# A change to a kernel

A Trainium2 kernel in Tile. Each change is traced through the code before it is run; then its result is given, and at the end why.

## The reference

~~~python
import math
import jax, jax.numpy as jnp
from jax import lax
import numpy as np
D_MODEL = 1024
BATCH = 1
SEQ = 1024
DEPTH = 1
CHUNK = 64
MIX_WIDTH = D_MODEL
RET_WIDTH = MIX_WIDTH // 2
CONV_WIDTH_CH = MIX_WIDTH - RET_WIDTH
RET_HEADS = 4
RET_HEAD_DIM = RET_WIDTH // RET_HEADS
CONV_GROUPS = 4
CONV_K = 3
D_FF = 2816
ROPE_BASE = 10000.0
N_IN_COLS = 4 * RET_WIDTH + 3 * CONV_WIDTH_CH
N_ADA = 6
EPS = 1e-6
kernel_name = 'hybrid_retention_shortconv_convffn_adaln'
def rms_norm(x, g):
    xf = x.astype(jnp.float32)
    y = xf * lax.rsqrt(jnp.mean(xf * xf, axis=-1, keepdims=True) + EPS)
    return (y * g.astype(jnp.float32)).astype(x.dtype)
def modulate(h, shift, scale):
    return h * (1.0 + scale[:, None, :]) + shift[:, None, :]
def causal_dwconv(x, w, b):
    ch = x.shape[-1]
    y = lax.conv_general_dilated(
        x, w[:, None, :].astype(x.dtype), window_strides=(1,),
        padding=[(CONV_K - 1, 0)], dimension_numbers=('NWC', 'WIO', 'NWC'),
        feature_group_count=ch)
    return y + b.astype(x.dtype)
def rotary(x, positions):
    dh = x.shape[-1]
    inv_freq = ROPE_BASE ** (-jnp.arange(0, dh, 2, dtype=jnp.float32) / dh)
    ang = positions.astype(jnp.float32)[..., None] * inv_freq
    cos = jnp.cos(ang)[:, :, None, :].astype(x.dtype)
    sin = jnp.sin(ang)[:, :, None, :].astype(x.dtype)
    x1, x2 = jnp.split(x, 2, axis=-1)
    return jnp.concatenate([x1 * cos - x2 * sin, x2 * cos + x1 * sin], axis=-1)
def chunk_retention(q, k, v, log_gamma):
    b, s, h, dk = q.shape
    dv = v.shape[-1]
    n = s // CHUNK
    q = q.reshape(b, n, CHUNK, h, dk).astype(jnp.float32) * (dk ** -0.5)
    k = k.reshape(b, n, CHUNK, h, dk).astype(jnp.float32)
    v = v.reshape(b, n, CHUNK, h, dv).astype(jnp.float32)
    j = jnp.arange(CHUNK, dtype=jnp.float32)
    intra_decay = jnp.exp(jnp.abs(j[:, None] - j[None, :])[None] * log_gamma[:, None, None])
    scores = jnp.einsum('bnihd,bnjhd->bnhij', q, k) * intra_decay
    intra = jnp.einsum('bnhij,bnjhv->bnihv', scores, v)
    k_w = jnp.exp((CHUNK - 1 - j)[:, None] * log_gamma[None, :])
    kv = jnp.einsum('bnjhd,jh,bnjhv->nbhdv', k, k_w, v)
    chunk_decay = jnp.exp(CHUNK * log_gamma)[None, :, None, None]
    def step(state, kv_n):
        return state * chunk_decay + kv_n, state
    _, prev = lax.scan(step, jnp.zeros((b, h, dk, dv), jnp.float32), kv)
    q_w = jnp.exp((j + 1.0)[:, None] * log_gamma[None, :])
    cross = jnp.einsum('bnihd,ih,nbhdv->bnihv', q, q_w, prev)
    return (intra + cross).reshape(b, s, h, dv)
def setup_inputs(seed: int = 0) -> dict:
    key = jax.random.key(seed)
    ks = jax.random.split(key, 20)
    f32 = jnp.float32
    nrm = lambda k, shape, scale: jax.random.normal(k, shape, f32) * scale
    x = jax.random.normal(ks[0], (BATCH, SEQ, D_MODEL), f32)
    c = jax.random.normal(ks[1], (BATCH, D_MODEL), f32)
    positions = jnp.broadcast_to(jnp.arange(SEQ, dtype=jnp.int32)[None, :], (BATCH, SEQ))
    return {
        'x': x,
        'c': c,
        'positions': positions,
        'w_ada': nrm(ks[2], (D_MODEL, N_ADA * D_MODEL), D_MODEL ** -0.5),
        'b_ada': nrm(ks[3], (N_ADA * D_MODEL,), 0.02),
        'norm1_g': 1.0 + nrm(ks[4], (D_MODEL,), 0.02),
        'w_in': nrm(ks[5], (D_MODEL, N_IN_COLS), D_MODEL ** -0.5),
        'conv_mix_w': nrm(ks[6], (CONV_K, CONV_WIDTH_CH), CONV_K ** -0.5),
        'conv_mix_b': nrm(ks[7], (CONV_WIDTH_CH,), 0.02),
        'ret_norm_g': 1.0 + nrm(ks[8], (RET_WIDTH,), 0.02),
        'conv_norm_g': 1.0 + nrm(ks[9], (CONV_WIDTH_CH,), 0.02),
        'w_out': nrm(ks[10], (MIX_WIDTH, D_MODEL), MIX_WIDTH ** -0.5),
        'norm2_g': 1.0 + nrm(ks[11], (D_MODEL,), 0.02),
        'w_up': nrm(ks[12], (D_MODEL, 2 * D_FF), D_MODEL ** -0.5),
        'conv_ffn_w': nrm(ks[13], (CONV_K, 2 * D_FF), CONV_K ** -0.5),
        'conv_ffn_b': nrm(ks[14], (2 * D_FF,), 0.02),
        'w_down': nrm(ks[15], (D_FF, D_MODEL), D_FF ** -0.5),
        'final_g': 1.0 + nrm(ks[16], (D_MODEL,), 0.02),
    }
def reference(x, c, positions, w_ada, b_ada, norm1_g, w_in, conv_mix_w, conv_mix_b,
              ret_norm_g, conv_norm_g, w_out, norm2_g, w_up, conv_ffn_w, conv_ffn_b,
              w_down, final_g):
    b, s, _ = x.shape
    log_gamma = jnp.log(1.0 - 2.0 ** (-5.0 - jnp.arange(RET_HEADS, dtype=jnp.float32)))
    for _layer in range(DEPTH):
        mod = jax.nn.silu(c) @ w_ada + b_ada
        sh1, sc1, gt1, sh2, sc2, gt2 = jnp.split(mod, N_ADA, axis=-1)
        h = modulate(rms_norm(x, norm1_g), sh1, sc1)
        proj = h @ w_in
        q, k, v, g, hc, gb, gc = jnp.split(proj, 7, axis=-1)
        q = rotary(q.reshape(b, s, RET_HEADS, RET_HEAD_DIM), positions)
        k = rotary(k.reshape(b, s, RET_HEADS, RET_HEAD_DIM), positions)
        v = v.reshape(b, s, RET_HEADS, RET_HEAD_DIM)
        o = chunk_retention(q, k, v, log_gamma)
        mu = jnp.mean(o, axis=-1, keepdims=True)
        var = jnp.mean(jnp.square(o - mu), axis=-1, keepdims=True)
        o = ((o - mu) * lax.rsqrt(var + EPS)).reshape(b, s, RET_WIDTH)
        ret_out = jax.nn.silu(g) * (o * ret_norm_g).astype(x.dtype)
        conv_y = gb * causal_dwconv(gc * hc, conv_mix_w, conv_mix_b)
        conv_out = rms_norm(conv_y, conv_norm_g)
        mixed = jnp.concatenate([ret_out, conv_out], axis=-1) @ w_out
        x = x + gt1[:, None, :] * mixed
        h = modulate(rms_norm(x, norm2_g), sh2, sc2)
        u = causal_dwconv(h @ w_up, conv_ffn_w, conv_ffn_b)
        ua, ub = jnp.split(u, 2, axis=-1)
        x = x + gt2[:, None, :] * ((jax.nn.silu(ua) * ub) @ w_down)
    return rms_norm(x, final_g)
_drawn_inputs = setup_inputs
def setup_inputs(seed=0):
    import zlib
    import numpy as np
    out = dict(_drawn_inputs(seed))
    spreads = {}
    factors = {'norm1_g': 3.384,
     'conv_mix_b': 64.0,
     'ret_norm_g': 44.594,
     'conv_norm_g': 54.29,
     'norm2_g': 12.014,
     'conv_ffn_b': 28.556,
     'final_g': 24.271}
    for name, (base, spread) in spreads.items():
        noise = np.random.default_rng([zlib.crc32(name.encode()), seed]).standard_normal(out[name].shape)
        drawn = base * np.exp(spread * noise) if base else spread * noise
        out[name] = __import__('jax').numpy.asarray(drawn.astype(out[name].dtype))
    for name, factor in factors.items():
        out[name] = (out[name] * factor).astype(out[name].dtype)
    return out
~~~

## The kernel

This version passes the check below. Parts that the changes do not touch are left out, as marked.

~~~python
import math
from contextlib import ExitStack
import numpy as np
import concourse.bass as bass
import concourse.tile as tile
from concourse import mybir
from concourse._compat import with_exitstack
F32 = mybir.dt.float32
F32R = mybir.dt.float32r
I32 = mybir.dt.int32
AF = mybir.ActivationFunctionType
ALU = mybir.AluOpType
PSUM = bass.MemoryType.PSUM
P = 128
T = 1024
D = 1024
KT = D // P
TB = T // P
H = 4
DFF = 2816
NF = DFF // P
EPS = 1e-6
PI_IN = 3.1415925
TWO_PI = 2.0 * math.pi
MAGIC_1 = 1.5 * 2.0**23
MAGIC_4096 = 1.5 * 2.0**35
C1 = 6.25
C2 = 68.0 / 2048.0
C3 = -75.0 / 2.0**22
C4 = 68.0 / 2.0**30
C5 = TWO_PI - C1 - C2 - C3 - C4
def consts():
# ... lines 33 to 37 left out
    sc = P ** -0.5
    mask = np.exp(dist[:, None, :] * lg[None, :, None]) * sc * seen[:, None, :]
# ... lines 40 to 44 left out
    small = np.concatenate([np.eye(P), kw, inv_freq], axis=1).astype(np.float32)
    return np.ascontiguousarray(big), np.ascontiguousarray(small), [float(g) for g in gam]
CONST_BIG, CONST_SMALL, GAMMA = consts()
@with_exitstack
def layer(ctx: ExitStack, tc: tile.TileContext, a: dict, out: bass.AP):
# ... lines 50 to 52 left out
    cst = ctx.enter_context(tc.tile_pool(name="cst", bufs=1))
    wts = ctx.enter_context(tc.tile_pool(name="wts", bufs=1))
    wk = ctx.enter_context(tc.tile_pool(name="wk", bufs=1))
    slab = ctx.enter_context(tc.tile_pool(name="slab", bufs=1))
    def w4(name):
        return wk.tile([P, T], F32, tag="w4", name=name, bufs=6)
    def mul_add(o, i0, s, i1):
        nc.vector.scalar_tensor_tensor(out=o, in0=i0, scalar=s, in1=i1, op0=ALU.mult, op1=ALU.add)
    def raw_tile(name):
        return wts.tile([P, 8, P], F32, tag="wr", name=name, bufs=3)
    def flat(t):
        return t.rearrange("p a b -> p (a b)")
    def split(raw, name, fold=None):
        src = flat(raw)
        if fold is not None:
            nc.gpsimd.tensor_tensor(out=src, in0=src, in1=fold, op=ALU.mult)
        hi = wts.tile([P, 1024], F32R, tag="wh", name=f"{name}_h", bufs=4)
        lo = wts.tile([P, 1024], F32R, tag="wl", name=f"{name}_l", bufs=4)
        nc.scalar.copy(hi, src)
        nc.vector.tensor_tensor(out=lo, in0=src, in1=hi.bitcast(F32), op=ALU.subtract)
        return hi, lo
    def mm3(ps, st, mv, start, stop):
        nc.tensor.matmul(ps, st[0], mv[0], start=start, stop=False)
# ... lines 76 to 87 stand in the diff
    nc.vector.memset(ones, 1.0)
    nhalf = cst.tile([P, 8], F32, name="nhalf")
    nc.vector.memset(nhalf, -0.5)
    halfpi = cst.tile([P, 1], F32, name="halfpi")
    nc.vector.memset(halfpi, math.pi / 2)
    def rows(dst, src):
        nc.sync.dma_start(dst, src.rearrange("(r q) -> r q", q=P))
    psA = tc.tile_pool(name="psA", bufs=1, space=PSUM)
# ... lines 96 to 105 stand in the diff
    def rstd_of(ss, n, name, w=1):
        r = cst.tile([P, w], F32, tag=f"rstd{w}", name=name, bufs=6)
        nc.gpsimd.tensor_scalar(out=r, in0=ss, scalar1=1.0 / n, scalar2=EPS, op0=ALU.mult, op1=ALU.add)
        nc.gpsimd.tensor_tensor(out=r, in0=r, in1=nhalf[:, :w], op=ALU.pow)
        return r
    def sumsq(src, junk, name):
# ... lines 112 to 160 stand in the diff
    def ada_acc(acc, w, k0, kn):
        for k in range(kn):
            s = scol[:, k0 + k : k0 + k + 1]
            if k0 + k == 0:
                nc.vector.tensor_scalar(out=acc, in0=w[:, k], scalar1=s, scalar2=None, op0=ALU.mult)
# ... lines 166 to 176 stand in the diff
        nc.sync.dma_start(raw.rearrange("p (k c) b -> p k (c b)", k=2), src.rearrange("(k p) c -> p k c", p=P))
        hi, lo = split(raw, name)
        return hi.rearrange("p (k c) -> p k c", k=2), lo.rearrange("p (k c) -> p k c", k=2)
    def tok_major(pieces, kp, ps, tb):
        for kk in range(2):
            k = 2 * kp + kk
# ... lines 183 to 214 stand in the diff
    for kp in range(4):
        for j in range(2):
# ... lines 217 to 266 stand in the diff
        t2 = t[:, 512:1024].rearrange("p (h w d) -> p h w d", h=H, w=2)
        c1 = cos[:, tb].unsqueeze(1).to_broadcast([P, 2 * H, 64])
        s1 = sin[:, tb].unsqueeze(1).to_broadcast([P, H, 64])
        p4 = ps.rearrange("p (h w d) -> p h w d", h=H, w=2)
        d4 = dst.rearrange("p (h w d) -> p h w d", h=H, w=2)
        nc.vector.tensor_tensor(
            out=t[:, 0:512].rearrange("p (h d) -> p h d", d=64), in0=ps.rearrange("p (h d) -> p h d", d=64), in1=c1, op=ALU.mult
        )
        nc.vector.tensor_tensor(out=t2[:, :, 0], in0=p4[:, :, 1], in1=s1, op=ALU.mult)
        nc.vector.tensor_tensor(out=t2[:, :, 1], in0=p4[:, :, 0], in1=s1, op=ALU.mult)
        nc.gpsimd.tensor_tensor(out=d4[:, :, 0], in0=t1[:, :, 0], in1=t2[:, :, 0], op=ALU.subtract)
        nc.gpsimd.tensor_tensor(out=d4[:, :, 1], in0=t1[:, :, 1], in1=t2[:, :, 1], op=ALU.add)
    gt1 = cst.tile([P, D], F32, tag="row", name="gt1", bufs=2)
    gt2 = cst.tile([P, D], F32, tag="row", name="gt2", bufs=2)
    m2 = cst.tile([P, 16], F32, name="m2")
    def ada_group(ps_of):
        for dst, c0 in ((gt1, 2048), (gt2, 5120)):
            nc.sync.dma_start(dst, a["b_ada"][c0 : c0 + D].partition_broadcast(P))
        for what, c0 in (("g1", 2048), ("sc", 4096), ("sh", 3072), ("g2", 5120)):
            for hf in range(2):
                c = c0 + hf * 512
                acc = cst.tile([P, 512], F32, tag="acc", name=f"acc_{what}_{hf}", bufs=2)
# ... lines 289 to 295 left out
                ps = ps_of(f"pada_{what}_{hf}")
                if what[0] == "g":
                    dst = (gt1 if what == "g1" else gt2)[:, hf * 512 : (hf + 1) * 512]
                    nc.tensor.matmul(ps[:, 0:512], ones, acc, start=True, stop=True)
                    nc.vector.tensor_tensor(out=dst, in0=ps[:, 0:512], in1=dst, op=ALU.add)
                else:
                    for j in range(4):
                        nc.tensor.matmul(ps[:, j : j + 1], acc[:, j * P : (j + 1) * P], ones[:, 0:1], start=True, stop=True)
                    b = ba[:, c // P : c // P + 4]
                    o = 0 if what == "sc" else 8
                    dst = m2[:, o + 4 * hf : o + 4 * hf + 4]
                    nc.vector.tensor_tensor(out=dst, in0=ps[:, 0:4], in1=b, op=ALU.add)
                    if what == "sc":
                        g = g2c[:, 4 * hf : 4 * hf + 4]
                        nc.vector.scalar_tensor_tensor(out=dst, in0=dst, scalar=1.0, in1=g, op0=ALU.add, op1=ALU.mult)
                yield
    ps_ada = [mA]
    ada = ada_group(lambda n: ps_ada[0](n))
    def ada_step(n):
        for _ in range(n):
            next(ada, None)
# ... lines 317 to 323 stand in the diff
            for j in range(4):
                tok_major(kp_, kp, ps2[j // 2][:, (j % 2) * 512 : (j % 2 + 1) * 512], hf * 4 + j)
# ... lines 326 to 345 stand in the diff
        for kp in range(4):
            for j in range(4):
                tok_major(qp_, kp, ps2[j // 2][:, (j % 2) * 512 : (j % 2 + 1) * 512], hf * 4 + j)
        for j in range(4):
            tb = hf * 4 + j
            rotary(q[j], ps2[j // 2][:, (j % 2) * 512 : (j % 2 + 1) * 512], tb, f"rq_{tb}")
        return q
    oT = []
    state = [None]
    def ret_block(blk, qb):
        hs = lambda h: slice(h * P, (h + 1) * P)
        kb = k_[:, blk]
        vb = v[:, blk]
        pk = rB(f"pkT_{blk}")
        for h in range(H):
            nc.tensor.transpose(pk[:, hs(h)], kb[:, hs(h)], ident)
# ... lines 362 to 376 left out
        prev = state[0]
# ... lines 378 to 414 left out
        for h in range(H):
            nc.scalar.activation(oT[h][:, blk * P : (blk + 1) * P], pT[:, hs(h)], AF.Copy, scale=rng[:, h : h + 1])
    def w_col_piece(w, c0, name, fold=None):
        raw = raw_tile(name)
        nc.sync.dma_start(raw, w[:, c0 : c0 + P].rearrange("(k p) c -> p k c", p=P))
        hi, lo = split(raw, name)
        return hi.rearrange("p (k c) -> p k c", k=KT), lo.rearrange("p (k c) -> p k c", k=KT)
    def feat_major(w, ps, mv_of, hfs=(0, 1)):
        for hf in hfs:
            for k in range(KT):
                mm3(ps[:, hf * 512 : (hf + 1) * 512], (w[0][:, k], w[1][:, k]), mv_of(k, hf), k == 0, k == KT - 1)
    def h1(k, hf):
        s = slice(hf * 512, (hf + 1) * 512)
        return hh[:, k, s], hl[:, k, s]
    q0 = q_half(0)
    for h in range(H):
# ... lines 431 to 445 stand in the diff
    def mix_put(kt, src):
        for hf in range(2):
            s = src[:, hf * 512 : (hf + 1) * 512]
            hi = mixes[hf][:, 0, kt]
            nc.scalar.copy(hi, s)
            nc.vector.tensor_tensor(out=mixes[hf][:, 1, kt], in0=s, in1=hi.bitcast(F32), op=ALU.subtract)
    sgs = [g_proj(h) for h in range(2)]
    ret_pool.__exit__(None, None, None)
    mix_pool = tc.tile_pool(name="mix_pool", bufs=1)
    mp = mix_pool.__enter__()
    mixes[0] = slab.tile([P, 2, KT, 512], F32R, tag="S2", name="mix0")
    mixes[1] = mp.tile([P, 2, KT, 512], F32R, name="mix1")
    for h in range(H):
        sg = sgs[h] if h < 2 else g_proj(h)
# ... lines 460 to 472 stand in the diff
        nc.scalar.activation(dst, src, AF.Identity, scale=w2, bias=b)
        mul_add(dst[:, 1:T], src[:, 0 : T - 1], w1, dst[:, 1:T])
        mul_add(dst[:, 2:T], src[:, 0 : T - 2], w0, dst[:, 2:T])
    for f in range(4):
# ... lines 477 to 485 stand in the diff
                nc.scalar.copy(t, ps)
            elif nm == "hc":
                nc.vector.tensor_tensor(out=t, in0=t, in1=ps, op=ALU.mult)
                y = w4(f"y_{f}")
                conv3(y, t, cmw[:, f : f + 1], cmw[:, 4 + f : 5 + f], cmw[:, 8 + f : 9 + f], cmb[:, f : f + 1])
            else:
                nc.vector.tensor_tensor(out=y, in0=y, in1=ps, op=ALU.mult)
                ys.append(y)
                if f == 0:
                    nc.scalar.activation(ssq, y, AF.Square)
                else:
# ... lines 497 to 514 stand in the diff
            nc.sync.dma_start(flat(raw), a["w_out"][k * P : (k + 1) * P, :])
            w = split(raw, f"wo_{tbs[0]}_{k}")
            for tb in tbs:
                m = mixes[tb // 4]
                s = slice((tb % 4) * P, (tb % 4 + 1) * P)
# ... lines 520 to 585 stand in the diff
        nc.scalar.activation(ta, ta, AF.Silu)
        g = NF + f
        conv3(tb_, pb, fc(0, g), fc(1, g), fc(2, g), fc(3, g))
        nc.vector.tensor_tensor(out=ta, in0=ta, in1=tb_, op=ALU.mult)
        hi = ap_.tile([P, T], F32R, tag="ah", name=f"ah_{f}", bufs=4)
        lo = ap_.tile([P, T], F32R, tag="al", name=f"al_{f}", bufs=4)
        nc.scalar.copy(hi, ta)
        nc.vector.tensor_tensor(out=lo, in0=ta, in1=hi.bitcast(F32), op=ALU.subtract)
        return hi, lo
    def down_w(f):
# ... lines 596 to 633 stand in the diff
]
def build(arrays):
    import concourse.bacc as bacc
    nc = bacc.Bacc("TRN2", target_bir_lowering=False, num_devices=1, dynamic_dma_scratch_size=1024)
    aps = {}
    for name, arr in arrays.items():
        aps[name] = nc.dram_tensor(name, arr.shape, mybir.dt.from_np(arr.dtype), kind="ExternalInput").ap()
    out = nc.dram_tensor("out_0_dram", (1, T, D), F32, kind="ExternalOutput").ap()
    with tile.TileContext(nc) as tc:
        layer(tc, {n.replace("in_", "", 1).rsplit("_dram", 1)[0]: ap for n, ap in aps.items()}, out)
    return nc
def pack(inputs):
    arrays = {f"in_{n}_dram": np.ascontiguousarray(inputs[n]) for n in _INS}
# ... lines 647 to 655 left out
~~~

## The check

Each version is built for the chip and then run in the instruction-level simulator with its race detector on. The run must end, and the outputs must be finite and agree with the reference within bounds. A version can fail by a data race, a semaphore race, a deadlock, NaN or inf, wrong values, a read of memory that it has not written, or a refusal by the build. The simulator fills memory that was never written with NaN and refuses most reads of bytes that still belong to an earlier tile. Tile gives a tile its slot at its first write; tiles of one tag take their slots in the order in which the code first writes them, while other ready work may be reordered; a deadlock over slots is found when the kernel is built.

## Change 1, to the kernel above

~~~diff
--- before.py
+++ after.py
@@ -76,12 +76,10 @@
         nc.tensor.matmul(ps, st[0], mv[1], start=False, stop=False)
         nc.tensor.matmul(ps, st[1], mv[0], start=False, stop=stop)
     small = cst.tile([P, P + H + 64], F32, name="small")
-    nc.sync.dma_start(small, a["const_small"])
     ident = small[:, 0:P]
     kwcol = small[:, P : P + H]
     invf = small[:, P + H :]
     crow = cst.tile([8, P], F32, name="crow")
-    nc.sync.dma_start(crow, a["c"].rearrange("o (r q) -> (o r) q", q=P))
     posi = cst.tile([8, P], I32, name="posi")
     vrow = cst.tile([92, P], F32, name="vrow")
     ones = cst.tile([P, P], F32, name="ones")
@@ -96,10 +94,6 @@
     psa = psA.__enter__()
     def mA(name):
         return psa.tile([P, 1024], F32, tag="mA", name=name, bufs=4)
-    pc = mA("pc")
-    nc.tensor.transpose(pc[:, 0:8], crow, ident[:8, :8])
-    scol = cst.tile([P, 8], F32, name="scol")
-    nc.scalar.activation(scol, pc[:, 0:8], AF.Silu)
     xnT_pool = tc.tile_pool(name="xnT_pool", bufs=1)
     xp = xnT_pool.__enter__()
     xnT = xp.tile([P, KT, T], F32, name="xnT")
@@ -112,49 +106,49 @@
         ss = cst.tile([P, 1], F32, tag="ss", name=name, bufs=6)
         nc.scalar.activation(junk, src, AF.Square, accum_out=ss)
         return ss
+    hh = slab.tile([P, KT, T], F32R, tag="S0", name="hh")
+    hl = slab.tile([P, KT, T], F32R, tag="S1", name="hl")
+    stage = slab.tile([P, 4, KT, 256], F32, tag="S2", name="stage")
     xts = {}
     def x_load(tb):
         if tb < TB:
-            xts[tb] = w4(f"x_{tb}")
+            xts[tb] = w4(f"x_{tb}") if tb < 6 else cst.tile([P, D], F32, tag="row", name=f"x_{tb}", bufs=2)
             nc.sync.dma_start(xts[tb], x[tb * P : (tb + 1) * P, :])
-    for tb in range(3):
+    ada_src = a["w_ada"][:, 0:2048].rearrange("(k p) (s c) -> p k s c", p=P, s=2)
+    def ada1_load(k):
+        w = stage[:, k % 4]
+        for j in range(2):
+            nc.sync.dma_start(w[:, :, j * P : (j + 1) * P], ada_src[:, :, j, k * P : (k + 1) * P])
+    TA = 6
+    TOK_A = TA * P
+    nc.sync.dma_start(crow, a["c"].rearrange("o (r q) -> (o r) q", q=P))
+    x_load(0)
+    nc.sync.dma_start(small, a["const_small"])
+    for tb in range(1, TA):
         x_load(tb)
-    nc.sync.dma_start(posi, a["positions"].rearrange("o (r q) -> (o r) q", q=P))
+    pc = mA("pc")
+    nc.tensor.transpose(pc[:, 0:8], crow, ident[:8, :8])
+    scol = cst.tile([P, 8], F32, name="scol")
+    nc.scalar.activation(scol, pc[:, 0:8], AF.Silu)
+    ada1_load(0)
     rows(vrow[0:48], a["b_ada"])
     rows(vrow[48:56], a["norm1_g"])
-    rows(vrow[56:64], a["norm2_g"])
-    rows(vrow[64:68], a["ret_norm_g"])
-    rows(vrow[68:72], a["conv_norm_g"])
-    for t in range(3):
-        rows(vrow[72 + 4 * t : 76 + 4 * t], a["conv_mix_w"][t])
-    rows(vrow[84:88], a["conv_mix_b"])
-    for tb in range(TB):
+    def x_norm(tb):
         xt = xts[tb]
-        xn = w4(f"xn_{tb}")
-        ss = sumsq(xt, xn, f"ss1_{tb}")
+        ss = sumsq(xt, hl[:, tb] if tb < TA else w4(f"junk_{tb}"), f"ss1_{tb}")
         r = rstd_of(ss, D, f"r1_{tb}")
-        nc.vector.tensor_scalar(out=xn, in0=xt, scalar1=r, scalar2=None, op0=ALU.mult)
-        x_load(tb + 3)
+        nc.vector.tensor_scalar(out=xt, in0=xt, scalar1=r, scalar2=None, op0=ALU.mult)
         pt = mA(f"xT_{tb}")
         for k in range(KT):
-            nc.tensor.transpose(pt[:, k * P : (k + 1) * P], xn[:, k * P : (k + 1) * P], ident)
+            nc.tensor.transpose(pt[:, k * P : (k + 1) * P], xt[:, k * P : (k + 1) * P], ident)
         dst = xnT[:, :, tb * P : (tb + 1) * P]
         src = pt.rearrange("p (k t) -> p k t", k=KT)
-        if tb % 2:
+        if tb % 3 == 2:
+            nc.scalar.copy(dst, src)
+        else:
             nc.vector.tensor_copy(dst, src)
-        else:
-            nc.scalar.copy(dst, src)
-    pv = mA("pv")
-    nc.tensor.transpose(pv[:, 0:88], vrow[:88], ident[:88, :88])
-    vcol = cst.tile([P, 88], F32, name="vcol")
-    nc.vector.tensor_copy(vcol, pv[:, 0:88])
-    ba = vcol[:, 0:48]
-    g1c = vcol[:, 48:56]
-    g2c = vcol[:, 56:64]
-    rng = vcol[:, 64:68]
-    cng = vcol[:, 68:72]
-    cmw = vcol[:, 72:84]
-    cmb = vcol[:, 84:88]
+    for tb in range(TA):
+        x_norm(tb)
     def ada_load(dst, k0, kn, c0, cn):
         src = a["w_ada"][k0 * P : (k0 + kn) * P, c0 : c0 + cn]
         nc.sync.dma_start(dst, src.rearrange("(k p) c -> p k c", p=P))
@@ -166,11 +160,6 @@
             else:
                 mul_add(acc, w[:, k], s, acc)
     adac = cst.tile([P, 32], F32, name="adac")
-    hh = slab.tile([P, KT, T], F32R, tag="S0", name="hh")
-    hl = slab.tile([P, KT, T], F32R, tag="S1", name="hl")
-    vk = slab.tile([P, 2, TB, 512], F32, tag="S2", name="vk")
-    v = vk[:, 0]
-    k_ = vk[:, 1]
     def w_in_piece(c0, kp, name):
         raw = raw_tile(name)
         src = a["w_in"][kp * 256 : (kp + 1) * 256, c0 : c0 + 512]
@@ -183,32 +172,89 @@
             st = (hh[:, k, tb * P : (tb + 1) * P], hl[:, k, tb * P : (tb + 1) * P])
             mv = (pieces[kp][0][:, kk], pieces[kp][1][:, kk])
             mm3(ps, st, mv, k == 0, k == KT - 1)
-    pvs = [mA(f"pv_{i}") for i in range(3)]
-    vp = []
-    for k in range(KT):
-        wa = [raw_tile(f"ada1_{k}_{j}") for j in range(2)]
-        for j, c0 in enumerate((1024, 0)):
-            ada_load(wa[j], 0, 8, c0 + k * P, P)
-        if k % 2 == 0:
-            vp.append(w_in_piece(1024, k // 2, f"wv_{k // 2}"))
+    vp = [w_in_piece(1024, 0, "wv_0")]
+    ada1_load(1)
+    nc.sync.dma_start(posi, a["positions"].rearrange("o (r q) -> (o r) q", q=P))
+    rows(vrow[56:64], a["norm2_g"])
+    rows(vrow[64:68], a["ret_norm_g"])
+    rows(vrow[68:72], a["conv_norm_g"])
+    nc.sync.dma_start(vrow[72:84], a["conv_mix_w"].rearrange("t (r q) -> (t r) q", q=P))
+    rows(vrow[84:88], a["conv_mix_b"])
+    pv1 = mA("pv1")
+    nc.tensor.transpose(pv1[:, 0:56], vrow[:56], ident[:56, :56])
+    vcol = cst.tile([P, 88], F32, name="vcol")
+    nc.vector.tensor_copy(vcol[:, 0:56], pv1[:, 0:56])
+    ba = vcol[:, 0:48]
+    g1c = vcol[:, 48:56]
+    g2c = vcol[:, 56:64]
+    rng = vcol[:, 64:68]
+    cng = vcol[:, 68:72]
+    cmw = vcol[:, 72:84]
+    cmb = vcol[:, 84:88]
+    b1p = cst.tile([P, 8], F32, name="b1p")
+    nc.vector.tensor_scalar(out=b1p, in0=ba[:, 8:16], scalar1=1.0, scalar2=None, op0=ALU.add)
+    NDVE = 5
+    def ada1(k):
+        w = stage[:, k % 4]
+        for kt in range(NDVE):
+            s = scol[:, kt : kt + 1]
+            if kt == 0:
+                nc.vector.tensor_scalar(out=w[:, 0], in0=w[:, 0], scalar1=s, scalar2=None, op0=ALU.mult)
+            else:
+                mul_add(w[:, 0], w[:, kt], s, w[:, 0])
+        for kt in range(NDVE, KT):
+            nc.scalar.activation(w[:, kt], w[:, kt], AF.Copy, scale=scol[:, kt : kt + 1])
+            if kt > NDVE:
+                nc.gpsimd.tensor_tensor(out=w[:, NDVE], in0=w[:, NDVE], in1=w[:, kt], op=ALU.add)
+        nc.gpsimd.tensor_tensor(out=w[:, 0], in0=w[:, 0], in1=w[:, NDVE], op=ALU.add)
+        if k + 2 < KT:
+            if k % 2 == 0:
+                vp.append(w_in_piece(1024, k // 2 + 1, f"wv_{k // 2 + 1}"))
+            ada1_load(k + 2)
+    def ada1_col(k):
+        w = stage[:, k % 4]
         pa = mA(f"pa_{k}")
         for j in range(2):
-            acc = cst.tile([P, 512], F32, tag="acc", name=f"acc1_{k}_{j}", bufs=2)
-            ada_acc(acc[:, 0:P], wa[j], 0, 8)
-            nc.tensor.matmul(pa[:, j : j + 1], acc[:, 0:P], ones[:, 0:1], start=True, stop=True)
-        sc = adac[:, 2 * k : 2 * k + 1]
-        sh = adac[:, 2 * k + 1 : 2 * k + 2]
-        nc.vector.tensor_scalar(out=sc, in0=pa[:, 0:1], scalar1=ba[:, 8 + k : 9 + k], scalar2=1.0, op0=ALU.add, op1=ALU.add)
-        nc.vector.tensor_scalar(out=sh, in0=pa[:, 1:2], scalar1=ba[:, k : k + 1], scalar2=None, op0=ALU.add)
-        nc.vector.tensor_scalar(out=sc, in0=sc, scalar1=g1c[:, k : k + 1], scalar2=None, op0=ALU.mult)
-        xk = xnT[:, k]
-        nc.vector.tensor_scalar(out=xk, in0=xk, scalar1=sc, scalar2=sh, op0=ALU.mult, op1=ALU.add)
-        nc.scalar.copy(hh[:, k], xk)
-        nc.vector.tensor_tensor(out=hl[:, k], in0=xk, in1=hh[:, k].bitcast(F32), op=ALU.subtract)
-        for tb in range(6):
+            nc.tensor.matmul(pa[:, j : j + 1], w[:, 0, j * P : (j + 1) * P], ones[:, 0:1], start=True, stop=True)
+        sh = adac[:, 2 * k : 2 * k + 1]
+        sc = adac[:, 2 * k + 1 : 2 * k + 2]
+        nc.vector.tensor_scalar(out=sc, in0=pa[:, 1:2], scalar1=b1p[:, k : k + 1], scalar2=g1c[:, k : k + 1], op0=ALU.add, op1=ALU.mult)
+        nc.vector.tensor_scalar(out=sh, in0=pa[:, 0:1], scalar1=ba[:, k : k + 1], scalar2=None, op0=ALU.add)
+    def mod1(k, t0, t1):
+        xk = xnT[:, k, t0:t1]
+        nc.scalar.activation(xk, xk, AF.Identity, scale=adac[:, 2 * k + 1 : 2 * k + 2], bias=adac[:, 2 * k : 2 * k + 1])
+        nc.scalar.copy(hh[:, k, t0:t1], xk)
+        nc.vector.tensor_tensor(out=hl[:, k, t0:t1], in0=xk, in1=hh[:, k, t0:t1].bitcast(F32), op=ALU.subtract)
+    ada1(0)
+    ada1_col(0)
+    mod1(0, 0, TOK_A)
+    ada1(1)
+    ada1_col(1)
+    pvs = [mA(f"pv_{i}") for i in range(3)]
+    for k in range(KT):
+        if k + 1 < KT:
+            mod1(k + 1, 0, TOK_A)
+        if k + 2 < KT:
+            ada1(k + 2)
+        if k in (5, 6):
+            x_load(1 + k)
+        if k == 3:
+            pv2 = mA("pv2")
+            nc.tensor.transpose(pv2[:, 0:88], vrow[:88], ident[:88, :88])
+            nc.vector.tensor_copy(vcol[:, 56:88], pv2[:, 56:88])
+        for tb in range(TA):
             st = (hh[:, k, tb * P : (tb + 1) * P], hl[:, k, tb * P : (tb + 1) * P])
             mv = (vp[k // 2][0][:, k % 2], vp[k // 2][1][:, k % 2])
             mm3(pvs[tb // 2][:, (tb % 2) * 512 : (tb % 2 + 1) * 512], st, mv, k == 0, k == KT - 1)
+        if k + 2 < KT:
+            ada1_col(k + 2)
+        if k in (5, 6):
+            x_norm(1 + k)
+    for k in range(KT):
+        mod1(k, TOK_A, T)
+    vk = slab.tile([P, 2, TB, 512], F32, tag="S2", name="vk")
+    v = vk[:, 0]
+    k_ = vk[:, 1]
     for i in range(3):
         nc.scalar.copy(v[:, 2 * i : 2 * i + 2], pvs[i].rearrange("p (t c) -> p t c", t=2))
     p67 = mA("pv_67")
@@ -217,50 +263,6 @@
             tok_major(vp, kp, p67[:, j * 512 : (j + 1) * 512], 6 + j)
     nc.scalar.copy(v[:, 6:8], p67.rearrange("p (t c) -> p t c", t=2))
     xnT_pool.__exit__(None, None, None)
-    tab = cst.tile([P, 2 * H * P], F32, tag="tab", name="tab")
-    nc.sync.dma_start(tab, a["const_big"])
-    mask = tab[:, 0 : H * P]
-    qwt = tab[:, H * P :]
-    cos = cst.tile([P, TB, 64], F32, name="cos")
-    sin = cst.tile([P, TB, 64], F32, name="sin")
-    posf = cst.tile([8, P], F32, name="posf")
-    nc.vector.tensor_copy(posf, posi)
-    pp = mA("pp")
-    nc.tensor.transpose(pp[:, 0:8], posf, ident[:8, :8])
-    posc = cst.tile([P, 8], F32, name="posc")
-    nc.vector.tensor_copy(posc, pp[:, 0:8])
-    ra = w4("rope_a")
-    rb = w4("rope_b")
-    ang, nh, nl, tmp = ra[:, 0:512], ra[:, 512:1024], rb[:, 0:512], rb[:, 512:1024]
-    for tb in range(TB):
-        nc.vector.tensor_scalar(out=ang[:, tb * 64 : (tb + 1) * 64], in0=invf, scalar1=posc[:, tb : tb + 1], scalar2=None, op0=ALU.mult)
-    def vs(o, i, s1, op0, s2=None, op1=None):
-        if op1 is None:
-            nc.vector.tensor_scalar(out=o, in0=i, scalar1=s1, scalar2=None, op0=op0)
-        else:
-            nc.vector.tensor_scalar(out=o, in0=i, scalar1=s1, scalar2=s2, op0=op0, op1=op1)
-    vs(nh, ang, 1.0 / TWO_PI, ALU.mult, MAGIC_4096, ALU.add)
-    vs(nh, nh, -MAGIC_4096, ALU.add)
-    mul_add(ang, nh, -C1, ang)
-    mul_add(ang, nh, -C2, ang)
-    mul_add(ang, nh, -C3, ang)
-    mul_add(tmp, nh, -C4, ang)
-    vs(nl, tmp, 1.0 / TWO_PI, ALU.mult, MAGIC_1, ALU.add)
-    vs(nl, nl, -MAGIC_1, ALU.add)
-    mul_add(ang, nl, -C1, ang)
-    mul_add(ang, nl, -C2, ang)
-    mul_add(ang, nh, -C4, ang)
-    mul_add(ang, nl, -C3, ang)
-    mul_add(ang, nh, -C5, ang)
-    mul_add(ang, nl, -(C4 + C5), ang)
-    vs(tmp, ang, math.pi, ALU.is_gt, -TWO_PI, ALU.mult)
-    vs(nl, ang, -math.pi, ALU.is_lt, TWO_PI, ALU.mult)
-    nc.vector.tensor_tensor(out=tmp, in0=tmp, in1=nl, op=ALU.add)
-    nc.vector.tensor_tensor(out=ang, in0=ang, in1=tmp, op=ALU.add)
-    vs(ang, ang, PI_IN, ALU.min, -PI_IN, ALU.max)
-    nc.scalar.activation(sin.rearrange("p a b -> p (a b)"), ang, AF.Sin)
-    nc.scalar.activation(tmp, ang, AF.Abs)
-    nc.scalar.activation(cos.rearrange("p a b -> p (a b)"), tmp, AF.Sin, scale=-1.0, bias=halfpi)
     def rotary(dst, ps, tb, name):
         t = w4(name)
         t1 = t[:, 0:512].rearrange("p (h w d) -> p h w d", h=H, w=2)
@@ -317,7 +319,50 @@
     kp_ = []
     for i in range(4):
         kp_.append(w_in_piece(512, i, f"wk_{i}"))
-        ada_step(1)
+    tab = cst.tile([P, 2 * H * P], F32, tag="tab", name="tab")
+    nc.sync.dma_start(tab, a["const_big"])
+    mask = tab[:, 0 : H * P]
+    qwt = tab[:, H * P :]
+    cos = cst.tile([P, TB, 64], F32, name="cos")
+    sin = cst.tile([P, TB, 64], F32, name="sin")
+    posf = cst.tile([8, P], F32, name="posf")
+    nc.vector.tensor_copy(posf, posi)
+    pp = mA("pp")
+    nc.tensor.transpose(pp[:, 0:8], posf, ident[:8, :8])
+    posc = cst.tile([P, 8], F32, name="posc")
+    nc.vector.tensor_copy(posc, pp[:, 0:8])
+    ra = w4("rope_a")
+    rb = w4("rope_b")
+    ang, nh, nl, tmp = ra[:, 0:512], ra[:, 512:1024], rb[:, 0:512], rb[:, 512:1024]
+    for tb in range(TB):
+        nc.vector.tensor_scalar(out=ang[:, tb * 64 : (tb + 1) * 64], in0=invf, scalar1=posc[:, tb : tb + 1], scalar2=None, op0=ALU.mult)
+    def vs(o, i, s1, op0, s2=None, op1=None):
+        if op1 is None:
+            nc.vector.tensor_scalar(out=o, in0=i, scalar1=s1, scalar2=None, op0=op0)
+        else:
+            nc.vector.tensor_scalar(out=o, in0=i, scalar1=s1, scalar2=s2, op0=op0, op1=op1)
+    vs(nh, ang, 1.0 / TWO_PI, ALU.mult, MAGIC_4096, ALU.add)
+    vs(nh, nh, -MAGIC_4096, ALU.add)
+    mul_add(ang, nh, -C1, ang)
+    mul_add(ang, nh, -C2, ang)
+    mul_add(ang, nh, -C3, ang)
+    mul_add(tmp, nh, -C4, ang)
+    vs(nl, tmp, 1.0 / TWO_PI, ALU.mult, MAGIC_1, ALU.add)
+    vs(nl, nl, -MAGIC_1, ALU.add)
+    mul_add(ang, nl, -C1, ang)
+    mul_add(ang, nl, -C2, ang)
+    mul_add(ang, nh, -C4, ang)
+    mul_add(ang, nl, -C3, ang)
+    mul_add(ang, nh, -C5, ang)
+    mul_add(ang, nl, -(C4 + C5), ang)
+    vs(tmp, ang, math.pi, ALU.is_gt, -TWO_PI, ALU.mult)
+    vs(nl, ang, -math.pi, ALU.is_lt, TWO_PI, ALU.mult)
+    nc.vector.tensor_tensor(out=tmp, in0=tmp, in1=nl, op=ALU.add)
+    nc.vector.tensor_tensor(out=ang, in0=ang, in1=tmp, op=ALU.add)
+    vs(ang, ang, PI_IN, ALU.min, -PI_IN, ALU.max)
+    nc.scalar.activation(sin.rearrange("p a b -> p (a b)"), ang, AF.Sin)
+    nc.scalar.activation(tmp, ang, AF.Abs)
+    nc.scalar.activation(cos.rearrange("p a b -> p (a b)"), tmp, AF.Sin, scale=-1.0, bias=halfpi)
     for hf in range(2):
         ps2 = [mA(f"pk_{hf}_{i}") for i in range(2)]
         for kp in range(4):
@@ -326,20 +371,22 @@
         for j in range(4):
             tb = hf * 4 + j
             rotary(k_[:, tb], ps2[j // 2][:, (j % 2) * 512 : (j % 2 + 1) * 512], tb, f"rk_{tb}")
+        ada_step(2)
     psA.__exit__(None, None, None)
+    psR = tc.tile_pool(name="psR", bufs=1, space=PSUM)
+    psr = psR.__enter__()
     psB = tc.tile_pool(name="psB", bufs=1, space=PSUM)
     psb = psB.__enter__()
     def mB(name):
         return psb.tile([P, 1024], F32, tag="mB", name=name, bufs=2)
     def rB(name):
-        return psb.tile([P, 512], F32, tag="rB", name=name, bufs=4)
+        return psr.tile([P, 512], F32, tag="rB", name=name, bufs=4)
     ps_ada[0] = rB
     ret_pool = tc.tile_pool(name="ret_pool", bufs=1)
     rp = ret_pool.__enter__()
     qp_ = []
     for i in range(4):
         qp_.append(w_in_piece(0, i, f"wq_{i}"))
-        ada_step(1)
     def q_half(hf):
         q = [rp.tile([P, 512], F32, tag="q", name=f"q_{hf}_{j}", bufs=6) for j in range(4)]
         ps2 = [mB(f"pq_{hf}_{i}") for i in range(2)]
@@ -431,15 +478,17 @@
         oT.append(w4(f"oT_{h}"))
     for blk in range(4):
         ret_block(blk, q0[blk])
+        ada_step(1)
     q1 = q_half(1)
     for blk in range(4, 8):
         ret_block(blk, q1[blk - 4])
+        ada_step(1)
     mixes = [None, None]
     def g_proj(h):
         w = w_col_piece(a["w_in"], 1536 + h * P, f"wg_{h}")
-        ada_step(2)
         ps = mB(f"pg_{h}")
         feat_major(w, ps, h1)
+        ada_step(1)
         sg = w4(f"sg_{h}")
         nc.scalar.activation(sg, ps, AF.Silu)
         return sg
@@ -460,13 +509,12 @@
         nc.vector.tensor_tensor(out=sg, in0=sg, in1=oT[h], op=ALU.mult)
         mix_put(h, sg)
     psB.__exit__(None, None, None)
+    psR.__exit__(None, None, None)
     psC = tc.tile_pool(name="psC", bufs=1, space=PSUM)
     psc = psC.__enter__()
     def mC(name):
-        return psc.tile([P, 1024], F32, tag="mC", name=name, bufs=3)
-    def nC(name):
-        return psc.tile([P, 1024], F32, tag="nC", name=name, bufs=1)
-    ps_ada[0] = nC
+        return psc.tile([P, 1024], F32, tag="mC", name=name, bufs=4)
+    ps_ada[0] = mC
     ssq = cst.tile([P, T], F32, tag="tab", name="ssq")
     ys = []
     def conv3(dst, src, w0, w1, w2, b):
@@ -477,9 +525,9 @@
         pss = []
         for nm, c0 in (("gc", 3072), ("hc", 2048), ("gb", 2560)):
             w = w_col_piece(a["w_in"], c0 + f * P, f"w{nm}_{f}")
-            ada_step(1)
             ps = mC(f"p{nm}_{f}")
             feat_major(w, ps, h1)
+            ada_step(2)
             pss.append(ps)
             if nm == "gc":
                 t = w4(f"gc_{f}")
@@ -497,18 +545,33 @@
                     nc.scalar.activation(t, y, AF.Square)
                     nc.gpsimd.tensor_tensor(out=ssq, in0=ssq, in1=t, op=ALU.add)
     ada_step(40)
-    pr = nC("pr")
-    for hf in range(2):
-        nc.tensor.matmul(pr[:, hf * 512 : (hf + 1) * 512], ones, ssq[:, hf * 512 : (hf + 1) * 512], start=True, stop=True)
-    R = w4("R")
-    nc.vector.tensor_scalar(out=R, in0=pr, scalar1=1.0 / 512, scalar2=EPS, op0=ALU.mult, op1=ALU.add)
-    nc.gpsimd.tensor_tensor(out=R, in0=R, in1=nhalf[:, 0:1].to_broadcast([P, T]), op=ALU.pow)
-    for f in range(4):
-        nc.vector.scalar_tensor_tensor(out=ys[f], in0=ys[f], scalar=cng[:, f : f + 1], in1=R, op0=ALU.mult, op1=ALU.mult)
-        mix_put(4 + f, ys[f])
+    conv_norm = {}
+    def conv_norm_1():
+        pr = mC("pr")
+        for tb in range(TB):
+            nc.tensor.matmul(pr[:, tb : tb + 1], ssq[:, tb * P : (tb + 1) * P], ones[:, 0:1], start=True, stop=True)
+        ssc = cst.tile([P, TB], F32, name="ssc")
+        nc.vector.tensor_copy(ssc, pr[:, 0:TB])
+        rc = rstd_of(ssc, 512, "rc", TB)
+        dg = w4("diag")
+        nc.vector.tensor_tensor(
+            out=dg.rearrange("p (a b) -> p a b", a=TB),
+            in0=ident.unsqueeze(1).to_broadcast([P, TB, P]),
+            in1=rc.unsqueeze(2).to_broadcast([P, TB, P]),
+            op=ALU.mult,
+        )
+        conv_norm["dg"] = dg
+    def conv_norm_2():
+        R = mC("R")
+        dg = conv_norm["dg"]
+        for hf in range(2):
+            nc.tensor.matmul(R[:, hf * 512 : (hf + 1) * 512], ones, dg[:, hf * 512 : (hf + 1) * 512], start=True, stop=True)
+        for f in range(4):
+            nc.vector.scalar_tensor_tensor(out=ys[f], in0=ys[f], scalar=cng[:, f : f + 1], in1=R, op0=ALU.mult, op1=ALU.mult)
+            mix_put(4 + f, ys[f])
     x1 = slab.tile([P, TB, D], F32, tag="S0", name="x1")
     h2 = [slab.tile([P, 2, KT, 512], F32R, tag="S1", name="h2_0"), None]
-    def out_mm(tbs):
+    def out_mm(tbs, after):
         ps = {tb: mC(f"po_{tb}") for tb in tbs}
         for k in range(KT):
             raw = raw_tile(f"wo_{tbs[0]}_{k}")
@@ -520,66 +583,76 @@
                 for ch in range(2):
                     c = slice(ch * 512, (ch + 1) * 512)
                     mm3(ps[tb][:, c], (m[:, 0, k, s], m[:, 1, k, s]), (w[0][:, c], w[1][:, c]), k == 0, k == KT - 1)
+            if k in after:
+                after[k]()
         return ps
-    def out_evac(ps, tb):
+    xn2 = {}
+    def norm2(ps, tb, add):
         xt = w4(f"xr_{tb}")
         nc.sync.dma_start(xt, x[tb * P : (tb + 1) * P, :])
         t = w4(f"t1_{tb}")
         nc.vector.tensor_tensor(out=t, in0=ps, in1=gt1, op=ALU.mult)
-        nc.gpsimd.tensor_tensor(out=x1[:, tb], in0=t, in1=xt, op=ALU.add)
+        add.tensor_tensor(out=x1[:, tb], in0=t, in1=xt, op=ALU.add)
         ss = sumsq(x1[:, tb], t, f"ss2_{tb}")
         r = rstd_of(ss, D, f"r2_{tb}")
         nc.vector.tensor_scalar(out=t, in0=x1[:, tb], scalar1=r, scalar2=None, op0=ALU.mult)
-        pt = nC(f"x1T_{tb}")
+        xn2[tb] = t
+    def norm2_T(tb):
+        t = xn2[tb]
+        pt = mC(f"x1T_{tb}")
         for k in range(KT):
             nc.tensor.transpose(pt[:, k * P : (k + 1) * P], t[:, k * P : (k + 1) * P], ident)
         s = slice((tb % 4) * P, (tb % 4 + 1) * P)
         hd = h2[tb // 4]
         for k in range(KT):
             c = slice(k * P, (k + 1) * P)
-            nc.vector.tensor_scalar(
-                out=t[:, c], in0=pt[:, c], scalar1=m2[:, k : k + 1], scalar2=m2[:, 8 + k : 9 + k], op0=ALU.mult, op1=ALU.add
-            )
+            sc, sh = m2[:, k : k + 1], m2[:, 8 + k : 9 + k]
+            if k % 2:
+                nc.scalar.activation(t[:, c], pt[:, c], AF.Identity, scale=sc, bias=sh)
+            else:
+                nc.vector.tensor_scalar(out=t[:, c], in0=pt[:, c], scalar1=sc, scalar2=sh, op0=ALU.mult, op1=ALU.add)
         t3 = t.rearrange("p (k t) -> p k t", k=KT)
         nc.scalar.copy(hd[:, 0, :, s], t3)
         nc.vector.tensor_tensor(out=hd[:, 1, :, s], in0=t3, in1=hd[:, 0, :, s].bitcast(F32), op=ALU.subtract)
-    for tbs in ((0, 1, 2), (3, 4, 5), (6, 7)):
-        ps = out_mm(tbs)
-        if tbs[0] == 3:
-            h2[1] = slab.tile([P, 2, KT, 512], F32R, tag="S2", name="h2_1")
-        for tb in tbs:
-            out_evac(ps[tb], tb)
-    mix_pool.__exit__(None, None, None)
-    psC.__exit__(None, None, None)
-    psD = tc.tile_pool(name="psD", bufs=1, space=PSUM)
-    psd = psD.__enter__()
-    a_pool = tc.tile_pool(name="a_pool", bufs=1)
-    ap_ = a_pool.__enter__()
     fcol = cst.tile([P, 4 * 2 * NF], F32, name="fcol")
     frow = w4("frow")
     for t in range(4):
         src = a["conv_ffn_w"][t] if t < 3 else a["conv_ffn_b"]
         rows(frow[: 2 * NF, t * P : (t + 1) * P], src)
-    pf = psd.tile([P, 1024], F32, tag="up", name="pf", bufs=2)
+    ps = out_mm((0, 1, 2), {1: conv_norm_1, 2: conv_norm_2})
+    for tb in range(3):
+        norm2(ps[tb], tb, nc.gpsimd)
+    pf = mC("pf")
     for t in range(4):
         nc.tensor.transpose(pf[:, t * 2 * NF : (t + 1) * 2 * NF], frow[: 2 * NF, t * P : (t + 1) * P], ident[: 2 * NF, : 2 * NF])
     nc.vector.tensor_copy(fcol, pf[:, : 8 * NF])
+    ps = out_mm((3, 4, 5), {3: lambda: norm2_T(0), 4: lambda: norm2_T(1), 5: lambda: norm2_T(2)})
+    h2[1] = slab.tile([P, 2, KT, 512], F32R, tag="S2", name="h2_1")
+    for tb in range(3, 6):
+        norm2(ps[tb], tb, nc.gpsimd)
+    ps = out_mm((6, 7), {3: lambda: norm2_T(3), 5: lambda: norm2_T(4)})
+    for tb in range(6, 8):
+        norm2(ps[tb], tb, nc.vector)
+    mix_pool.__exit__(None, None, None)
+    a_pool = tc.tile_pool(name="a_pool", bufs=1)
+    ap_ = a_pool.__enter__()
     def fc(t, f):
         return fcol[:, t * 2 * NF + f : t * 2 * NF + f + 1]
     def h2_of(k, hf):
         return h2[hf][:, 0, k], h2[hf][:, 1, k]
-    def up(f):
+    def up_mm(f):
         wa = w_col_piece(a["w_up"], f * P, f"wa_{f}")
         wb = w_col_piece(a["w_up"], DFF + f * P, f"wb_{f}")
-        pa = psd.tile([P, 1024], F32, tag="up", name=f"ua_{f}", bufs=2)
-        pb = psd.tile([P, 1024], F32, tag="up", name=f"ub_{f}", bufs=2)
-        if f < 1:
-            for hf in range(2):
-                feat_major(wa, pa, h2_of, (hf,))
-                feat_major(wb, pb, h2_of, (hf,))
+        return wa, wb
+    def up(f, pre=None):
+        if pre is None:
+            wa, wb = up_mm(f)
+            pa = mC(f"ua_{f}")
+            feat_major(wa, pa, h2_of)
+            pb = mC(f"ub_{f}")
+            feat_major(wb, pb, h2_of)
         else:
-            feat_major(wa, pa, h2_of)
-            feat_major(wb, pb, h2_of)
+            pa, pb = pre
         ta = w4(f"ta_{f}")
         tb_ = w4(f"tb_{f}")
         conv3(ta, pa, fc(0, f), fc(1, f), fc(2, f), fc(3, f))
@@ -596,38 +669,97 @@
         raw = raw_tile(f"wd_{f}")
         nc.sync.dma_start(flat(raw), a["w_down"][f * P : (f + 1) * P, :])
         return split(raw, f"wd_{f}", fold=gt2)
-    def down(fs, acts, last):
-        ws = [down_w(f) for f in fs]
+    def down_mm(ps, tb, fs, ws, acts, all_fs, chs=(0, 1)):
+        s = slice(tb * P, (tb + 1) * P)
+        for ch in chs:
+            c = slice(ch * 512, (ch + 1) * 512)
+            for f in fs:
+                hi, lo = acts[f]
+                mm3(ps[:, c], (hi[:, s], lo[:, s]), (ws[f][0][:, c], ws[f][1][:, c]), f == all_fs[0], f == all_fs[-1])
+    def down(fs, acts):
+        ws = {f: down_w(f) for f in fs}
         for tb in range(TB):
-            s = slice(tb * P, (tb + 1) * P)
-            ps = psd.tile([P, 1024], F32, tag="dn", name=f"dn_{fs[0]}_{tb}", bufs=2)
-            for ch in range(2):
-                c = slice(ch * 512, (ch + 1) * 512)
-                for i, f in enumerate(fs):
-                    hi, lo = acts[f]
-                    mm3(ps[:, c], (hi[:, s], lo[:, s]), (ws[i][0][:, c], ws[i][1][:, c]), i == 0, i == len(fs) - 1)
+            ps = mC(f"dn_{fs[0]}_{tb}")
+            down_mm(ps, tb, fs, ws, acts, fs)
             nc.vector.tensor_tensor(out=x1[:, tb], in0=ps, in1=x1[:, tb], op=ALU.add)
-            if last:
-                y = w4(f"y_out_{tb}")
-                ss = sumsq(x1[:, tb], y, f"ss3_{tb}")
-                r = rstd_of(ss, D, f"r3_{tb}")
-                nc.vector.scalar_tensor_tensor(out=y, in0=x1[:, tb], scalar=r, in1=fg, op0=ALU.mult, op1=ALU.mult)
-                nc.sync.dma_start(out[s, :], y)
+    def down_last(fs, acts):
+        ws = {f: down_w(f) for f in fs}
+        ps = {}
+        for tb in range(4):
+            ps[tb] = mC(f"dn_{fs[0]}_{tb}")
+            down_mm(ps[tb], tb, fs[:-1], ws, acts, fs)
+        for tb in range(TB):
+            if tb < 4:
+                down_mm(ps[tb], tb, fs[-1:], ws, acts, fs)
+            elif tb < TB - 1:
+                ps[tb] = mC(f"dn_{fs[0]}_{tb}")
+                down_mm(ps[tb], tb, fs, ws, acts, fs)
+            else:
+                halves = [mC(f"dn_last_{ch}") for ch in range(2)]
+                for ch in range(2):
+                    down_mm(halves[ch], tb, fs, ws, acts, fs, (ch,))
+                final_last(halves)
+            if tb < TB - 1:
+                pin(nc.vector.tensor_tensor(out=x1[:, tb], in0=ps[tb], in1=x1[:, tb], op=ALU.add))
+                final_a(tb)
+                if tb:
+                    final_b(tb - 1)
+    fin = {}
+    pin = tc.keep_in_program_order
+    def final_a(tb):
+        y = w4(f"y_out_{tb}")
+        ss = sumsq(x1[:, tb], y, f"ss3_{tb}")
+        fin[tb] = y, rstd_of(ss, D, f"r3_{tb}")
+    def final_b(tb):
+        y, r = fin[tb]
+        pin(nc.vector.scalar_tensor_tensor(out=y, in0=x1[:, tb], scalar=r, in1=fg, op0=ALU.mult, op1=ALU.mult))
+        nc.sync.dma_start(out[tb * P : (tb + 1) * P, :], y)
+    def final_last(ps):
+        tb = TB - 1
+        y = w4("y_out_last")
+        xs = x1[:, tb]
+        half = [slice(0, 512), slice(512, 1024)]
+        ss = [cst.tile([P, 1], F32, name=f"ss3_last_{i}") for i in range(2)]
+        for i, c in enumerate(half):
+            pin(nc.vector.tensor_tensor(out=xs[:, c], in0=ps[i][:, c], in1=xs[:, c], op=ALU.add))
+            pin(nc.scalar.activation(y[:, c], xs[:, c], AF.Square, accum_out=ss[i]))
+            if i == 0:
+                pin(nc.gpsimd.tensor_scalar(out=ss[0], in0=ss[0], scalar1=1.0 / D, scalar2=EPS, op0=ALU.mult, op1=ALU.add))
+                final_b(tb - 1)
+            pin(nc.vector.tensor_tensor(out=xs[:, c], in0=xs[:, c], in1=fg[:, c], op=ALU.mult))
+        r = cst.tile([P, 1], F32, name="r3_last")
+        pin(nc.gpsimd.tensor_scalar(out=r, in0=ss[1], scalar1=1.0 / D, scalar2=ss[0], op0=ALU.mult, op1=ALU.add))
+        pin(nc.gpsimd.tensor_tensor(out=r, in0=r, in1=nhalf[:, 0:1], op=ALU.pow))
+        pin(nc.vector.tensor_scalar(out=y[:, half[0]], in0=xs[:, half[0]], scalar1=r, scalar2=None, op0=ALU.mult))
+        pin(nc.scalar.activation(y[:, half[1]], xs[:, half[1]], AF.Copy, scale=r))
+        for c in half:
+            nc.sync.dma_start(out[tb * P : (tb + 1) * P, c], y[:, c])
     fg = cst.tile([P, D], F32, tag="row", name="fg", bufs=2)
     nc.sync.dma_start(fg, a["final_g"].partition_broadcast(P))
     G = 2
     acts = {}
     prev = None
-    for g0 in range(0, NF, G):
+    wa, wb = up_mm(0)
+    first = mC("ua_0"), mC("ub_0")
+    feat_major(wa, first[0], h2_of, (0,))
+    norm2_T(5)
+    norm2_T(6)
+    feat_major(wb, first[1], h2_of, (0,))
+    norm2_T(7)
+    feat_major(wa, first[0], h2_of, (1,))
+    feat_major(wb, first[1], h2_of, (1,))
+    for g0 in range(0, NF - 2, G):
         fs = list(range(g0, g0 + G))
         for f in fs:
-            acts[f] = up(f)
+            acts[f] = up(f, first if f == 0 else None)
         if prev:
-            down(prev, acts, False)
+            down(prev, acts)
         prev = fs
-    down(prev, acts, True)
+    for f in (NF - 2, NF - 1):
+        acts[f] = up(f)
+    down_last(list(range(NF - 4, NF)), acts)
     a_pool.__exit__(None, None, None)
-    psD.__exit__(None, None, None)
+    psC.__exit__(None, None, None)
 _INS = [
     "x", "c", "positions", "w_ada", "b_ada", "norm1_g", "w_in", "conv_mix_w", "conv_mix_b", "ret_norm_g",
     "conv_norm_g", "w_out", "norm2_g", "w_up", "conv_ffn_w", "conv_ffn_b", "w_down", "final_g",
~~~

### Trace

1. Hunks in order.
 - Setup: the `small` and `crow` loads move later, and `pc`/`scol` move after them. `hh`, `hl` and a new `stage` (tag S2, [P,4,8,256]) are named early.
 - x is normalised in place. x_6 and x_7 use cst tag "row", and `hl[:, tb]` is the Square junk for tb < TA.
 - adaLN 1 is rebuilt as `ada1_load`, `ada1`, `ada1_col` and `mod1`. `vcol` is filled in two parts.
 - The rope tables move after the wk pieces.
 - `rB` gets its own pool psR. The `ada_step` calls are spread out. psC has one tag mC with 4 bufs and now lives to the end.
 - The conv norm goes through `ssc`, `rc`, `dg` and PSUM `R`.
 - `norm2` is split from `norm2_T`. `frow`/`pf` move earlier.
 - The down projection ends in `down_last`, `final_a/b/last`, with pinned order.

2. First reads of moved loads. `crow`, x_0 and `small` are loaded before `nc.tensor.transpose(pc[:, 0:8], crow, ident[:8, :8])`. `vrow[0:56]` is loaded before `transpose(pv1[:, 0:56], vrow[:56], ...)`. Rows 56 to 87 are loaded before pv2 at k==3, which fills `vcol[:, 56:88]`. `ba` and `g1c` (columns 0 to 55) are read after pv1. `g2c` is read only in `ada_group`, which runs after the whole k loop. The merged conv_mix_w load gives row 72+4t+r, as before. Closed.

3. w4 and "row" slots. x_0 to x_5 take all six w4 slots. The next w4 write is junk_6 at k==5, after x_0 was transposed. x_6 and x_7 take both "row" slots at k=5 and 6, and are last read by `x_norm(6)` and `x_norm(7)`. gt1 and gt2 are first written at the first `ada_step(2)`, after both. fg comes after `norm2(7)`, the last reader of gt1. No waiting cycle.

4. `hl` as junk. `sumsq` writes `hl[:, tb]`, all 1024 columns of rows 0 to 5, as F32R. `mod1(k, 0, 768)` and `mod1(k, 768, 1024)` later overwrite every row of hl and hh. Does a matmul read a Square value? The k loop uses tb 0 to 5 (columns below 768) after mod1(k). p67 reads columns 768 and up after the last loop of mod1. Closed.

5. `stage` ring. Loads 0 and 1 come first. `ada1(0)` loads 2 and `ada1(1)` loads 3. At loop k=0, `ada1(2)` loads 4 into slot 0, whose last reader is `ada1_col(0)`, before the loop. At k=3, `ada1(5)` loads 7 into slot 3; its reader `ada1_col(3)` ran at the end of k=1. Is a sum lost? kt 0..4 add into `w[:, 0]`. For kt 5..7, ACT scales each one and gpsimd adds 6 and 7 into 5, then 5 into 0. All eight are included.

6. Meaning of the columns. `ada_src` s=0 is columns 0..1023 (shift) and s=1 the scale. `pa[:, 0:1]` gives sh with `ba[:, k]`, and `pa[:, 1:2]` gives (pa + b1p)*g1c, with b1p = ba[8+k]+1. mod1 uses column 2k+1 as scale and 2k as bias. This agrees with the former formula.

7. vp pieces. Piece 0 comes first, then ada1(0), ada1(2) and ada1(4) append 1, 2 and 3. Loop k=6 reads vp[3], appended at k=2. Four wh and four wl slots are held until p67. The wk pieces follow. Closed.

8. PSUM mA, 4 slots of 2 banks. pv_0..2 are held, and the fourth rotates through pa_2, pa_3, pa_4, pv2, pa_5, pa_6, pa_7, xT_6, xT_7 and then p67. Each has readers before the next write in program order. `vk` on S2 is first written after stage's last read, `ada1_col(7)` at k=5. Both are 32768 bytes.

9. ada generator. Lines 289 to 295 are left out, so its number of yields is not shown; `ada_step(40)` exhausts up to 40 further steps before norm2 reads gt1 and norm2_T reads m2. The PSUM tile is asked for through `ps_ada[0]` and read before the yield at the end of its group, so none crosses a pool exit. psR stays open through the last `g_proj`; then ps_ada becomes mC. rB 4x1 bank plus mB 2x2 banks is 8. psB leaves before psR, in stack order.

10. Space in bytes. The printed cst tiles (with small columns at 32) come to about 25584 before the change; w4 24576, wts 45056, slab 98304, a phase pool of 32768 (xnT_pool, mix_pool or a_pool): 226288. Growth: b1p 32, ssc 32, rstd8 6x32=192, two ss3_last 64, r3_last 32, so 352, giving 226640. The Trainium skill gives 229376 active; with 1024 of DMA scratch 228352 remain. Hidden tiles would have to add more than about 1,550 bytes to this sum. Not decidable exactly, but no excess is shown.

11. Conv norm. `pr[:, tb]` = ssq block transposed times ones, the token sums. rc is [P,8], and `nhalf[:, :w]` is 8 wide. dg[p,a,b] = ident[p,b]*rc[p,a], so ones.T @ dg puts rc[b,a] at column a*128+b on every partition: the needed R. The stt has one PSUM input. Does out_mm read mixes too early? `conv_norm_2` runs after k==2, and kt 4 is first read at k=4. w4 at that time: four ys, frow, dg, exactly six; the last square's slot is freed first. ys and dg end before xr_0. Closed.

12. mC in out_mm. po_0..2 are held; the fourth slot goes pr, R, then pf. In the second group it serves x1T_0, 1, 2; in the third, two slots are left for x1T_3 and x1T_4. h2_1 takes S2 from mix0; its first write is `norm2_T(4)`, in the third group, after tb 3's reads of mix0. `norm2_T(3)` writes h2[0]. w4 holds three t1 tiles, frow and one or two xr: at most six, and xr frees at its add. ACT and DVE reading one bank of `pt` are both tile accesses that Tile orders.

13. First up. h2[0] is whole after norm2_T(3). The hf=1 products follow `norm2_T(7)`. The first writes ua_0, x1T_5, x1T_6, ub_0, x1T_7 fit four slots, as x1T_5 frees by itself. Each hf is its own bank, so `start` clears no other open group.

14. Down tail. g0 runs 0..18, so down covers 0..17; 18 to 21 go to `down_last`, needing four ah/al and four wh/wl slots: exactly available. ps[0..3] hold all mC slots with f 18..20; f=21 closes each without a restart. ps[4] waits for ps[0]'s evacuation, which precedes it. Are the two halves right? down_mm with (ch,) writes `ps[:, c]` and final_last reads `ps[i][:, c]`.

15. final_last. final_b covers 0..5 in the loop, then 6 inside. ss[0] becomes ss0/D+EPS, and r = ss1/D + ss[0], pow -0.5: EPS once. Square reads xs before the fg multiply in place. The immediate-plus-[P,1] scalar pair is on gpsimd in SBUF. Pinned order follows the dependencies, so it adds no cycle. What `tc.keep_in_program_order` does is not printed; the Trainium skill does not say.

16. Weighing. No step reached a fault. The riskiest new access is mix kt 4..7 written amid out_mm, closed by `{1: conv_norm_1, 2: conv_norm_2}` before k=4. What remains are the tight SBUF total and the left-out ada lines. The forecast is a pass.

Verdict before the run: it passes the check (chance of passing: 80 in 100).

### Result

The version passed the check.

## Why change 1 passed

A near version gave wrong values:

~~~text
output 0 (1, 1024, 1024): relative error 4.908e-01 (under 2e-2 is asked for); farthest at (0, 509, 326): 47.50777053833008 for -105.947265625
~~~

From that version to this one:

~~~diff
--- before.py
+++ after.py
@@ -136,5 +136,5 @@
     def x_norm(tb):
         xt = xts[tb]
-        ss = sumsq(xt, hl[:, tb], f"ss1_{tb}")
+        ss = sumsq(xt, hl[:, tb] if tb < TA else w4(f"junk_{tb}"), f"ss1_{tb}")
         r = rstd_of(ss, D, f"r1_{tb}")
         nc.vector.tensor_scalar(out=xt, in0=xt, scalar1=r, scalar2=None, op0=ALU.mult)
~~~

The riskiest place is the Square junk of the two late blocks. `x_norm(1 + k)` runs at the end of trips k=5 and k=6, for tb 6 and 7. By then `mod1(k + 1, 0, TOK_A)` has filled rows 6 and 7 of `hl`, columns 0 to 767, with the low parts of the modulated input.

`hl[:, tb] if tb < TA else w4(f"junk_{tb}")` sends those squares to w4 tiles. Rows 0 to 5 may serve as junk because their `x_norm` comes before every `mod1`.

The near version wrote squares of raw x over the whole of row 6, then row 7. The final `mod1(k, TOK_A, T)` restores columns 768 to 1023 only. The v matmuls of the next trip, and later every product that reads `hl` for tokens 0 to 767, added large squares in place of a small residue. The near version's message agrees with this: finite output, error 4.908e-01, farthest at token 509, below 768. Tile ordered the accesses, so no race was reported.

The rule is from the code: scratch must not cover bytes that hold live data.

On a chip. No chip run of this version is shown, and a pass in the simulator leaves that open.

The trace in hindsight. The forecast was right. Step 4 decided it: it asked whether a matmul can read a Square value and closed it for rows 0 to 5, and step 3 put junk_6 in w4. Neither says that rows 6 and 7 are already live when `x_norm(6)` and `x_norm(7)` run, and step 16 named mix kt 4 to 7 as the riskiest access instead. Steps 9 and 10 rested on left-out lines (ada yields, hidden tiles), and step 15 on an unprinted `tc.keep_in_program_order`; the pass settles these for the build and simulator.

To carry over. When a dead buffer serves as junk output and some calls move into a loop that fills it, check for each moved call whether its slice has already been written and is still to be read.
